# A change to a kernel

A Trainium2 kernel in Tile for eight cores. Each change is traced through the code before it is run; then its result is given, and at the end why.

## The inputs

From the reference program:

~~~python
D_MODEL = 1024
BATCH = 1
SEQ = 1024
DEPTH = 1
CHUNK = 64
Q_BLOCK = 128
PLE_DIM = 256
ROPE_THETA = 10000.0
DA_HEADS = 4
DA_QK_DIM = 64
DA_V_DIM = 128
DA_QK_W = DA_HEADS * 2 * DA_QK_DIM
DA_V_W = DA_HEADS * DA_V_DIM
ML_HEADS = 4
ML_DIM = 128
ML_W = ML_HEADS * ML_DIM
ML_CONV = 4
D_FF = 2816
FF_CONV = 3
EPS = 1e-6
IN_SIZES = (DA_QK_W, DA_QK_W, DA_V_W, 2 * ML_W, ML_W, ML_W, 2 * ML_HEADS, D_MODEL, D_MODEL)
N_IN = DA_QK_W * 2 + DA_V_W + 2 * ML_W + ML_W + ML_W + 2 * ML_HEADS + 2 * D_MODEL
kernel_name = "diffattn_mlstm_gated_hybrid_block"
_first_inputs = setup_float32
_narrow_inputs = setup_float32
~~~

The reference program's inputs, by name, type and shape, before any split over the cores:

~~~text
x: bfloat16 [1, 1024, 1024]
p: bfloat16 [1, 1, 1024, 256]
norm1_g: bfloat16 [1, 1024]
w_in: bfloat16 [1, 1024, 5640]
b_if: bfloat16 [1, 8]
conv_m_w: bfloat16 [1, 4, 1024]
lam_q1: bfloat16 [1, 64]
lam_k1: bfloat16 [1, 64]
lam_q2: bfloat16 [1, 64]
lam_k2: bfloat16 [1, 64]
da_norm_g: bfloat16 [1, 128]
ml_norm_g: bfloat16 [1, 128]
w_ya: bfloat16 [1, 512, 1024]
w_yb: bfloat16 [1, 512, 1024]
w_o: bfloat16 [1, 1024, 1024]
norm2_g: bfloat16 [1, 1024]
w_up: bfloat16 [1, 1024, 5632]
conv_f_w: bfloat16 [1, 3, 2816]
conv_f_b: bfloat16 [1, 2816]
w_down: bfloat16 [1, 2816, 1024]
w_ple: bfloat16 [1, 256, 1024]
w_pg: bfloat16 [1, 1024, 1024]
final_g: bfloat16 [1024]
~~~

## The kernel

This version passes the check below.

~~~python
import math
import numpy as np
import ml_dtypes
from concourse import mybir
import concourse.bass as bass
ACT = mybir.ActivationFunctionType
OP = mybir.AluOpType
AX = mybir.AxisListType
BF = mybir.dt.bfloat16
F32 = mybir.dt.float32
RG = [list(range(8))]
ALL8 = ("core_a", "core_b", "hbm")
EPS = 1e-6
NEG = -1.0e30
def input_shard_spec():
    return {"x": (None, ("core_a", "core_b", "hbm"), None)}
def _bf(a):
    return np.ascontiguousarray(a).astype(ml_dtypes.bfloat16)
def _tables():
    inv = 10000.0 ** (-np.arange(0, 64, 2, dtype=np.float64) / 64)
    ang = np.arange(1024)[None, :] * inv[np.arange(128) % 32][:, None]
    cs = np.concatenate([np.cos(ang), np.sin(ang)], axis=1).astype(np.float32)
    cb = np.zeros((8, 128, 450))
    for c in range(8):
        cb_ = cb[c]
        cb_[:, 449] = 1.0 if c else 0.0
        for p in range(128):
            if p % 64 < 32:
                cb_[p + 32, p] = -1.0
            else:
                cb_[p - 32, p] = 1.0
        s = np.arange(128)[:, None]
        t = np.arange(128)[None, :]
        cb_[:, 128:256] = np.where(s <= t, 0.0, NEG)
        cb_[0, 256:320] = 1
        cb_[0, 384:448] = NEG
    triu = (np.arange(128)[:, None] <= np.arange(128)[None, :])
    cf = np.concatenate([triu, np.eye(128)], axis=1).astype(np.float32)
    return cs, _bf(cb), cf
def kernel(tc, ins, outs):
    nc = tc.nc
    out = outs[0][0]
    V, S, T, G = nc.vector, nc.scalar, nc.tensor, nc.gpsimd
    SY = nc.sync
    pid = nc.partition_id()
    hid = pid % 4
    kind = pid // 4
    t_cs, t_cb, t_cf = _tables()
    I32 = mybir.dt.int32
    NE = 4
    def bc(ap, shape, axis):
        return ap.unsqueeze(axis).broadcast_to(shape)
    def exchange(dst, src, repeat=None, rearrange=None, stream=None, behind=None):
        kw = dict(stream=stream) if stream is not None else {}
        with tc.collective(replica_groups=RG, shared_outs=[dst], sems=1, **kw) as cc:
            (r,) = cc.sems
            a = dict(repeat=repeat) if repeat else dict(rearrange=rearrange)
            inc = cc.remote_dma_broadcast_einops(dst, src, remote_sem=r, **a)
            if behind:
                send = next(i for i in reversed(nc.cur_bb.bb.instructions) if "RemoteDMABroadcast" in type(i).__name__ or "Trigger" in type(i).__name__)
                with tc.issue_after(send):
                    behind()
            cc.wait_inc(r, inc, acquire=[dst])
    AG = "R p f -> S p R f"
    A2A = "R p S f -> S p R f"
    with (
        tc.tile_pool(name="cst", bufs=1) as cst,
        tc.tile_pool(name="pw", bufs=1) as pw,
    ):
        ms = tc.manual_schedule(engines={mybir.EngineType.SP})
        ms.__enter__()
        s1m = tc.tile_pool(name="s1", bufs=1)
        s1 = s1m.__enter__()
        pms = []
        def psum(name, bufs):
            m = tc.tile_pool(name=name, bufs=bufs, space=bass.MemoryType.PSUM)
            pms.append(m)
            return m.__enter__()
        w1 = s1.tile([128, 8, 128], BF, name="w1")
        w0 = s1.tile([128, 8, 136], BF, name="w0")
        w2 = s1.tile([128, 8, 128], BF, name="w2")
        w3 = s1.tile([128, 8, 128], BF, name="w3")
        cs = s1.tile([128, 2, 1024], F32, name="cs")
        W = {n: s1.tile([128, 8, 128], BF, name="w" + n) for n in ("ga", "gb")}
        pmm = psum("pmm", 3)
        ptr = psum("ptr", 2)
        psm = psum("psm", 1)
        x = ins["x"][0]
        xt = cst.tile([128, 1024], BF, name="xt")
        SY.dma_start(out=xt[:], in_=x)
        ident = cst.tile([128, 128], BF, name="ident")
        SY.dma_start(out=ident[:], in_=nc.inline_tensor(_bf(np.eye(128)), name="c_id")[:])
        g1b = s1.tile([128, 1024], BF, name="g1b")
        SY.dma_start(out=g1b[:], in_=ins["norm1_g"][0].partition_broadcast(128))
        w_in = ins["w_in"][0].rearrange("(k p) n -> p k n", p=128)
        def wload(t, c):
            SY.dma_start(out=t, in_=w_in[:, :, bass.ds(c, 128)])
        base = hid * 128 + kind * 1536
        wload(w1[:], base + 512)
        wload(w0[:, :, 0:128], base + 1024)
        SY.dma_start(out=w0[:, :, 128:136], in_=w_in[:, :, 3584:3592])
        NV = 106
        vrows = s1.tile([NV, 128], BF, name="vrows")
        SY.dma_start(out=vrows[0:66, :], in_=ins["conv_f_w"][0].rearrange("t (c p) -> (t c) p", p=128))
        SY.dma_start(out=vrows[66:88, :], in_=ins["conv_f_b"][0].rearrange("(c p) -> c p", p=128))
        SY.dma_start(out=vrows[88:96, :], in_=ins["norm2_g"][0].rearrange("(c p) -> c p", p=128))
        SY.dma_start(out=vrows[96:100, :], in_=ins["conv_m_w"][0][:, bass.ds(hid * 128, 128)])
        SY.dma_start(out=vrows[100:104, :], in_=ins["conv_m_w"][0][:, bass.ds(hid * 128 + 512, 128)])
        SY.dma_start(out=vrows[104:105, :], in_=ins["da_norm_g"][:, :])
        SY.dma_start(out=vrows[105:106, :], in_=ins["ml_norm_g"][:, :])
        cb = cst.tile([128, 450], BF, name="cb")
        rotm, mmask, half, dmask, flag = cb[:, 0:128], cb[:, 128:256], cb[0:1, 256:384], cb[0:1, 384:448], cb[:, 448:450].bitcast(F32)
        bif = s1.tile([128, 8], BF, name="bif")
        lamt = s1.tile([1, 4, 64], BF, name="lamt")
        cf = s1.tile([128, 256], F32, name="cf")
        triut, idf = cf[:, 0:128], cf[:, 128:256]
        cosk, sink = cs[:, 0, :], cs[:, 1, :]
        onesf = cst.tile([128, 128], F32, name="onesf")
        V.memset(onesf[:], 1.0)
        onesbb = cst.tile([128, 128], BF, name="onesbb")
        V.memset(onesbb[:], 1.0)
        RS = 1.0 / 16
        def rsqrt(y, x, n):
            t = cst.tile([128, 132], F32, name="rsq_t", bufs=1) if n > 4 else cst.tile([128, 4], F32, name="rsq_s", bufs=4)
            t = t[:, 0:n]
            V.tensor_scalar(y.bitcast(I32), x.bitcast(I32), -0.5, 1597463007.0, OP.mult, OP.add)
            for c in (-3.0, -12.0):
                if n == 1:
                    V.scalar_tensor_tensor(t, y, x, y, OP.mult, OP.mult)
                else:
                    V.tensor_tensor(t, y, x, OP.mult)
                    V.tensor_tensor(t, t, y, OP.mult)
                V.scalar_tensor_tensor(y, t, c, y, OP.add, OP.mult)
        junk = s1.tile([128, 1024], BF, name="junk", tag="P0", bufs=2)
        ss = s1.tile([128, 1], F32, name="ss1")
        S.activation(ss[:], onesf[:, 0:1], ACT.Square)
        sb = s1.tile([128, 1], F32, name="sb1")
        S.activation(junk[:, 0:512], xt[:, 0:512], ACT.Square, scale=0.5, accum_out=ss[:])
        V.tensor_tensor_reduce(out=junk[:, 512:1024], in0=xt[:, 512:1024], in1=xt[:, 512:1024], scale=0.25, scalar=256 * EPS, op0=OP.mult, op1=OP.add, accum_out=sb[:])
        hm = s1.tile([128, 1040], BF, name="hm")
        ptx = psm.tile([128, 512], F32, name="sm")
        for k in range(8):
            T.matmul(ptx[:, 2 * k:2 * k + 2], xt[:, k * 128:(k + 1) * 128], ident[:, 126:128], start=True, stop=True)
        V.tensor_tensor(ss[:], ss[:], sb[:], OP.add)
        rs1 = s1.tile([128, 1], F32, name="rs1")
        rsqrt(rs1[:], ss[:], 1)
        hs = s1.tile([128, 1024], BF, name="hs", tag="Wc", bufs=2)
        pt = ptr.tile([128, 8, 128], BF, name="pt")
        hf = s1.tile([128, 256], F32, name="hf", tag="P1", bufs=2)
        S.mul(hf[:], xt[:, 768:1024], rs1[:])
        G.tensor_tensor(hs[:, 768:1024], hf[:], g1b[:, 768:1024], OP.mult)
        for sl in (slice(0, 384), slice(384, 768)):
            V.scalar_tensor_tensor(hs[:, sl], xt[:, sl], rs1[:], g1b[:, sl], OP.mult, OP.mult)
        pt2 = ptr.tile([128, 8, 128], BF, name="pt")
        for k in range(8):
            lastt = T.transpose((pt, pt2)[k // 4][:, k % 4, :], hs[:, k * 128:(k + 1) * 128], ident[:])
        V.tensor_copy(hm[:, 0:512], pt[:, 0:4, :].rearrange("p k t -> p (k t)"))
        lasth = S.copy(hm[:, 512:1024], pt2[:, 0:4, :].rearrange("p k t -> p (k t)"))
        S.copy(hm[:, 1024:1040], ptx[:, 0:16])
        hTx = s1.tile([128, 8, 1040], BF, name="hT")
        hT = hTx[:, :, 0:1024].rearrange("p r (k t) -> p r k t", t=128)
        exchange(hTx[:], hm[:], repeat=AG)
        V.tensor_copy(w2[0:1, 0, 0:2], hm[0:1, 511:513])
        wload(w2[:], base)
        SY.dma_start(out=bif[:], in_=ins["b_if"][0].partition_broadcast(128))
        SY.dma_start(out=cb[:], in_=nc.inline_tensor(t_cb, name="c_cb")[bass.ds(pid, 1)].rearrange("o p f -> (o p) f"))
        SY.dma_start(out=cs[:].rearrange("p a b -> p (a b)"), in_=nc.inline_tensor(t_cs, name="c_cs")[:])
        SY.dma_start(out=cf[:], in_=nc.inline_tensor(t_cf, name="c_cf")[:])
        for n, k in enumerate(("lam_q1", "lam_k1", "lam_q2", "lam_k2")):
            SY.dma_start(out=lamt[:, n, :], in_=ins[k][:, :])
        wload(w3[:], hid * 128 + 3072)
        wload(W["ga"][:], pid * 128 + 3592)
        wload(W["gb"][:], pid * 128 + 4616)
        pp = cst.tile([128, 256], BF, name="pp")
        SY.dma_start(out=pp[:], in_=ins["p"][0, 0][bass.ds(pid * 128, 128), :])
        wy = pw.tile([128, 8, 1024], BF, name="wy")
        G.tensor_copy(wy[0:1, 0, 0:1], hTx[0:1, 0, 0:1])
        SY.dma_start(out=wy[:, 0:4, :], in_=ins["w_ya"][0].rearrange("(k p) n -> p k n", p=128))
        SY.dma_start(out=wy[:, 4:8, :], in_=ins["w_yb"][0].rearrange("(k p) n -> p k n", p=128))
        wo = pw.tile([128, 8, 1024], BF, name="wo")
        SY.dma_start(out=wo[:], in_=ins["w_o"][0].rearrange("(k p) n -> p k n", p=128))
        w_up = ins["w_up"][0].rearrange("(k p) n -> p k n", p=128)
        wff = []
        def ffload(pool, g, tag, after=None):
            u = pool.tile([128, 2, 8, 256], BF, name=f"wu{g}", tag=f"wu{tag}")
            if after is not None:
                G.tensor_copy(u[0:1, 0, 0, 0:1], after[0:1, 0, 0:1])
            SY.dma_start(out=u[:, 0], in_=w_up[:, :, g * 256:(g + 1) * 256])
            SY.dma_start(out=u[:, 1], in_=w_up[:, :, 2816 + g * 256:2816 + (g + 1) * 256])
            d = pool.tile([128, 2, 1024], BF, name=f"wd{g}", tag=f"wd{tag}")
            SY.dma_start(out=d[:], in_=ins["w_down"][0][g * 256:(g + 1) * 256, :].rearrange("(k p) n -> p k n", p=128))
            wff.append((u, d))
        for g in range(NE):
            ffload(pw, g, g)
        fgb = cst.tile([128, 1024], BF, name="fgb")
        SY.dma_start(out=fgb[:], in_=ins["final_g"][:].partition_broadcast(128))
        vec = cst.tile([128, NV], F32, name="vec")
        pv = pmm.tile([128, 1024], BF, name="mm")
        xT = cst.tile([128, 8, 132], BF, name="xT")
        pt = pmm.tile([128, 8, 128], BF, name="mm")
        with tc.issue_after(lastt.ins):
            T.transpose(pv[:, 0:NV], vrows[:], ident[0:NV, 0:NV])
            for k in range(8):
                T.transpose(pt[:, k, :], xt[:, k * 128:(k + 1) * 128], ident[:])
        with tc.issue_after(lasth.ins):
            S.copy(xT[:, :, 2:130], pt[:])
        V.tensor_copy(vec[:], pv[:, 0:NV])
        p = pmm.tile([128, 512], F32, name="mm")
        for _ in range(13):
            T.matmul(p[:], hm[:, 0:128], hm[:, 0:512], start=True, stop=True)
        def all_tok(k, c):
            return hT[:, 4 * c:4 * c + 4, k, :]
        def proj(pool, name, w, c):
            p = pool.tile([128, 512], F32, name=name)
            for k in range(8):
                T.matmul(p[:], w[:, k, 0:128], all_tok(k, c), start=(k == 0), stop=(k == 7))
            return p
        oX = cst.tile([128, 8, 130], BF, name="oX")
        rX = cst.tile([128, 8, 130], BF, name="rX")
        gst = cst.tile([128, 8, 2, 130], BF, name="gst")
        rgt = cst.tile([128, 8, 2, 130], BF, name="rgt")
        rg = [rgt[:, :, n, :] for n in range(2)]
        V.memset(oX[:, 0, 0:2], 0.0)
        V.memset(gst[:, 0, :, 0:2], 0.0)
        def merge_gates(pmm):
            for n, w in enumerate((W["ga"], W["gb"])):
                for c in range(2):
                    p = proj(pmm, "mm", w, c)
                    S.activation(gst[:, 4 * c:4 * c + 4, n, 2:130], p[:].rearrange("p (b t) -> p b t", t=128), ACT.Tanh, scale=0.5)
            V.tensor_copy(gst[:, 1:8, :, 0:2], gst[:, 0:7, :, 128:130])
        def attention(psc, pwt, pmm, psm):
            def scb():
                return psc.tile([128, 512], F32, name="sc")
            kT = s1.tile([128, 1024], BF, name="kT")
            qT = s1.tile([128, 1024], BF, name="qT")
            gda = s1.tile([128, 1], F32, name="gda")
            V.tensor_scalar(gda[:], vec[:, 104:105], 0.8, None, OP.mult)
            def rope(ps, dst, c):
                sl = slice(c * 512, (c + 1) * 512)
                zb = s1.tile([128, 512], BF, name="zb", bufs=2)
                S.copy(zb[:], ps[:])
                pr = psm.tile([128, 512], F32, name="sm")
                T.matmul(pr[:], rotm, zb[:], start=True, stop=True)
                t1 = s1.tile([128, 512], F32, name="t1", tag="P0", bufs=2)
                t2 = s1.tile([128, 512], F32, name="t2", tag="P1", bufs=2)
                V.tensor_tensor(t1[:], ps[:], cosk[:, sl], OP.mult)
                last = V.tensor_tensor(t2[:], pr[:], sink[:, sl], OP.mult)
                G.tensor_tensor(dst[:, sl], t1[:], t2[:], OP.add)
                return last
            for c in range(2):
                rope(proj(psc, "sc", w1, c), kT, c)
            for c in (1, 0):
                lastr = rope(proj(psc, "sc", w2, c), qT, c)
            vA = s1.tile([128, 8, 128], BF, name="vD")
            for h in range(2):
                p = pmm.tile([128, 512], F32, name="mm")
                for t in range(4):
                    for k in range(8):
                        T.matmul(p[:, t * 128:(t + 1) * 128], hT[:, 4 * h + t, k, :], w0[:, k, 0:128], start=(k == 0), stop=(k == 7))
                S.copy(vA[:, 4 * h:4 * h + 4, :], p[:].rearrange("p (t e) -> p t e", t=4))
            lp = s1.tile([1, 2, 64], F32, name="lp")
            with tc.issue_after(lastr.ins):
                V.tensor_tensor(lp[:, 0, :], lamt[:, 0, :], lamt[:, 1, :], OP.mult)
                V.tensor_tensor(lp[:, 1, :], lamt[:, 2, :], lamt[:, 3, :], OP.mult)
            ls = s1.tile([1, 2], F32, name="ls")
            V.tensor_reduce(ls[:], lp[:], AX.X, OP.add)
            le = s1.tile([1, 2], F32, name="le")
            S.activation(le[:], ls[:], ACT.Exp)
            nl = s1.tile([1, 1], F32, name="nl")
            V.tensor_tensor(nl[:], le[:, 1:2], le[:, 0:1], OP.subtract)
            V.tensor_scalar(nl[:], nl[:], -0.2, None, OP.add)
            pl = psm.tile([128, 512], F32, name="sm")
            T.matmul(pl[:, 0:1], onesf[0:1, :], nl[:], start=True, stop=True)
            nlam = s1.tile([128, 1], F32, name="nlam")
            V.tensor_copy(nlam[:], pl[:, 0:1])
            def da_tile(b, ls, n):
                ext = 128 * (b + 1)
                cuts = [(c0, min(ext, c0 + 512)) for c0 in range(0, ext, 512)]
                Ps = []
                for m in range(2):
                    qs = qT[64 * m:64 * m + 64, b * 128:(b + 1) * 128]
                    mx = s1.tile([128, 2], F32, name="mx", bufs=3)
                    ps = []
                    for i, (c0, c1) in enumerate(cuts):
                        p = scb()
                        T.matmul(p[:, 0:c1 - c0], qs, kT[64 * m:64 * m + 64, c0:c1], start=True, stop=c1 != ext)
                        if c1 == ext:
                            T.matmul(p[:, c1 - c0 - 64:c1 - c0], half, dmask, start=False, stop=True)
                        V.tensor_reduce(mx[:, i:i + 1], p[:, 0:c1 - c0], AX.X, OP.max)
                        ps.append(p)
                    nm = s1.tile([128, 1], F32, name="nm", bufs=3)
                    if len(cuts) == 2:
                        V.tensor_scalar(nm[:], mx[:, 0:1], mx[:, 1:2], -0.125, OP.max, OP.mult)
                    else:
                        V.tensor_scalar(nm[:], mx[:, 0:1], -0.125, None, OP.mult)
                    P = s1.tile([128, 1024], BF, name=f"P{m}", bufs=2)
                    for i, (c0, c1) in enumerate(cuts):
                        S.activation(P[:, c0:c1], ps[i][:, 0:c1 - c0], ACT.Exp, bias=nm[:], scale=0.125, accum_out=ls[:, i, m, n:n + 1])
                    Ps.append(P)
                return b, ext, Ps
            def da_mix(b, ext, Ps, ls, n):
                if ext > 512:
                    V.tensor_tensor(ls[:, 0, :, n], ls[:, 0, :, n], ls[:, 1, :, n], OP.add)
                r1 = s1.tile([128, 1], F32, name="r1", bufs=2)
                V.reciprocal(r1[:], ls[:, 0, 1, n:n + 1])
                V.scalar_tensor_tensor(r1[:], ls[:, 0, 0, n:n + 1], nlam[:], r1[:], OP.mult, OP.mult)
                dm = s1.tile([128, 128], BF, name="dm", bufs=2)
                V.tensor_scalar(dm[:], ident[:], r1[:], None, OP.mult)
                return dm
            def da_av(b, ext, Ps, dm, pO):
                nk = ext // 128
                WT = s1.tile([128, 8, 128], BF, name="WT", bufs=2)
                for k0 in range(0, nk, 4):
                    n = min(4, nk - k0)
                    pt = pwt.tile([128, 4, 128], F32, name="wt")
                    for j in range(n):
                        kb = slice((k0 + j) * 128, (k0 + j + 1) * 128)
                        T.matmul(pt[:, j, :], Ps[0][:, kb], ident[:], start=True, stop=False)
                        T.matmul(pt[:, j, :], Ps[1][:, kb], dm[:], start=False, stop=True)
                    (V.tensor_copy if k0 else S.copy)(WT[:, k0:k0 + n, :], pt[:, 0:n, :])
                for kb in range(nk):
                    T.matmul(pO, WT[:, kb, :], vA[:, kb, :], start=(kb == 0), stop=(kb == nk - 1))
            def da_norm(b, pO, ls):
                sq = s1.tile([128, 256], F32, name="sqda")
                ss = s1.tile([128, 2], F32, name="ssda", bufs=2)
                for n in range(2):
                    S.activation(sq[:, n * 128:(n + 1) * 128], pO[:, n * 128:(n + 1) * 128], ACT.Square, scale=1.0 / math.sqrt(128.0), accum_out=ss[:, n:n + 1])
                e2 = s1.tile([128, 2], F32, name="e2", bufs=2)
                V.scalar_tensor_tensor(e2[:], ls[:, 0, 0, :], EPS, ls[:, 0, 0, :], OP.mult, OP.mult)
                V.tensor_tensor(ss[:], ss[:], e2[:], OP.add)
                rsqrt(e2[:], ss[:], 2)
                pa = pwt.tile([128, 8, 128], BF, name="wt")
                for n in range(2):
                    ao = s1.tile([128, 128], BF, name="ao", bufs=2)
                    V.tensor_scalar(ao[:], pO[:, n * 128:(n + 1) * 128], e2[:, n:n + 1], RS, OP.mult, OP.mult)
                    T.transpose(pa[:, n, :], ao[:], ident[:])
                S.mul(oX[:, b:b + 2, 2:130], pa[:, 0:2, :], gda[:])
            with tc.high_priority():
                tiles = {}
                lss = {}
                pO = None
                def rest(c):
                    nonlocal pO
                    ls = lss[c // 2]
                    if c % 2:
                        pO = psm.tile([128, 512], F32, name="sm")
                    b, ext, Ps = tiles[c]
                    da_av(b, ext, Ps, da_mix(b, ext, Ps, ls, c % 2), pO[:, (c % 2) * 128:(c % 2) * 128 + 128])
                    if c % 2 == 0:
                        da_norm(c, pO, ls)
                for b in range(7, -1, -1):
                    if b % 2:
                        lss[b // 2] = s1.tile([128, 2, 2, 2], F32, name="ls2", bufs=3)
                    tiles[b] = da_tile(b, lss[b // 2], b % 2)
                    if b < 7:
                        rest(b + 1)
                rest(0)
                V.tensor_copy(oX[:, 1:8, 0:2], oX[:, 0:7, 128:130])
            merge_gates(pmm)
        def mlstm(psc, ptr, pmm, psm):
            def scb():
                return psc.tile([128, 512], F32, name="sc")
            gmlh = s1.tile([128, 1], F32, name="gmlh")
            V.tensor_scalar(gmlh[:], vec[:, 105:106], 0.5, None, OP.mult)
            dg = s1.tile([128, 8, 128], BF, name="dg")
            for t in range(8):
                V.tensor_scalar(dg[:, t, :], ident[:], vec[:, 96 + t:97 + t], None, OP.mult)
            zk = s1.tile([128, 1028], BF, name="zk")
            zq = s1.tile([128, 1028], BF, name="zq")
            V.memset(zk[:, 0:3], 0.0)
            V.memset(zq[:, 0:3], 0.0)
            vA = s1.tile([128, 8, 130], BF, name="vA")
            V.memset(vA[:, :, 128:130], 1.0)
            gl = s1.tile([128, 8, 8], F32, name="gl")
            for t0 in range(0, 8, 3):
                n = min(8, t0 + 3) - t0
                p = pmm.tile([128, 512], F32, name="mm")
                for t in range(n):
                    for k in range(8):
                        T.matmul(p[:, t * 136:(t + 1) * 136], hT[:, t0 + t, k, :], w0[:, k, :], start=(k == 0), stop=(k == 7))
                pv = p[:, 0:n * 136].rearrange("p (t e) -> p t e", e=136)
                S.copy(vA[:, t0:t0 + n, 0:128], pv[:, :, 0:128])
                V.tensor_tensor(gl[:, t0:t0 + n, :], pv[:, :, 128:136], bc(bif[:], [128, n, 8], 1), OP.add)
            a_sb = s1.tile([128, 8], F32, name="a_sb")
            Wt = s1.tile([128, 8, 128], BF, name="Wt")
            wkb = s1.tile([128, 8], F32, name="wkb")
            dec = s1.tile([128, 8], F32, name="dec")
            wie = s1.tile([128, 2, 8], F32, name="wie")
            gi = s1.tile([128, 8], F32, name="gi")
            gf = s1.tile([128, 8], F32, name="gf")
            with tc.high_priority():
                V.tensor_copy(gi[:], gl[:, :, bass.ds(hid, 1)].rearrange("p t o -> p (t o)"))
                V.tensor_copy(gf[:], gl[:, :, bass.ds(hid + 4, 1)].rearrange("p t o -> p (t o)"))
                na = s1.tile([128, 8], F32, name="na")
                V.scalar_tensor_tensor(na[:], gf[:], -1.0, gf[:], OP.mult, OP.min)
                ex = s1.tile([128, 8], F32, name="ex")
                S.activation(ex[:], na[:], ACT.Exp)
                sp = s1.tile([128, 8], F32, name="sp")
                S.activation(sp[:], ex[:], ACT.Ln, bias=1.0)
                lf = s1.tile([128, 8], F32, name="lf")
                V.scalar_tensor_tensor(lf[:], gf[:], 0.0, sp[:], OP.min, OP.subtract)
                LP = s1.tile([128, 9], F32, name="LP")
                V.memset(LP[:, 0:1], 0.0)
                V.tensor_tensor_scan(LP[:, 1:9], onesf[:, 0:8], lf[:], 0.0, OP.mult, OP.add)
                pb = psm.tile([128, 512], F32, name="sm")
                T.matmul(pb[:, 0:8], triut, lf[:], start=True, stop=False)
                T.matmul(pb[:, 0:8], onesf[:], LP[:, 0:8], start=False, stop=True)
                V.tensor_tensor(a_sb[:], gi[:], pb[:, 0:8], OP.subtract)
                Bs = s1.tile([128, 8], F32, name="Bs")
                V.tensor_copy(Bs[:], pb[:, 0:8])
                pr = psm.tile([128, 512], F32, name="sm")
                T.matmul(pr[0:8, 0:128], a_sb[:], idf, start=True, stop=True)
                T.matmul(pr[0:8, 128:256], Bs[:], idf, start=True, stop=True)
                ab8 = s1.tile([8, 256], F32, name="ab8")
                V.tensor_copy(ab8[:], pr[0:8, 0:256])
                m8 = s1.tile([8, 128], F32, name="m8")
                V.tensor_tensor_scan(m8[:], ab8[:, 0:128], ab8[:, 0:128], 0.0, OP.max, OP.max)
                pr = psm.tile([128, 512], F32, name="sm")
                T.matmul(pr[0:1, 0:8], m8[:, 127:128], idf[0:8, 0:8], start=True, stop=True)
                mc = s1.tile([1, 9], F32, name="mc")
                V.memset(mc[:, 0:1], 0.0)
                V.tensor_tensor_scan(mc[:, 1:9], onesf[0:1, 0:8], pr[0:1, 0:8], 0.0, OP.mult, OP.max)
                pr = psm.tile([128, 512], F32, name="sm")
                T.matmul(pr[0:8, 0:1], mc[:, 0:8], onesf[0:1, 0:1], start=True, stop=True)
                T.matmul(pr[:, 8:17], onesf[0:1, :], mc[:], start=True, stop=True)
                mcb = s1.tile([128, 17], F32, name="mcb")
                V.tensor_copy(mcb[0:8, 9:10], pr[0:8, 0:1])
                V.tensor_copy(mcb[:, 0:9], pr[:, 8:17])
                dk = s1.tile([128, 2, 8], F32, name="dk")
                V.tensor_tensor(dk[:, 0], mcb[:, 0:8], mcb[:, 1:9], OP.subtract)
                V.tensor_tensor(dk[:, 1], a_sb[:], mcb[:, 1:9], OP.subtract)
                S.activation(dec[:], dk[:, 0], ACT.Exp)
                S.activation(wkb[:], dk[:, 1], ACT.Exp)
                mo = s1.tile([8, 128], F32, name="mo")
                V.tensor_scalar(mo[:], m8[:], mcb[0:8, 9:10], None, OP.max)
                mdi = s1.tile([8, 8, 128], F32, name="mdi")
                V.tensor_tensor(mdi[:], bc(mo[:], [8, 8, 128], 1), bc(idf[0:8, 0:8], [8, 8, 128], 2), OP.mult)
                for c in range(2):
                    pM = psm.tile([128, 512], F32, name="sm")
                    T.matmul(pM[:], onesf[0:8, :], mdi[:, 4 * c:4 * c + 4].rearrange("o b i -> o (b i)"), start=True, stop=True)
                    wa = s1.tile([128, 4, 128], F32, name="wa", tag="P0", bufs=2)
                    V.tensor_tensor(wa[:], bc(a_sb[:, 4 * c:4 * c + 4], [128, 4, 128], 2), pM[:].rearrange("p (b i) -> p b i", b=4), OP.subtract)
                    G.tensor_tensor(wa[:], wa[:], bc(mmask, [128, 4, 128], 1), OP.add)
                    S.activation(Wt[:, 4 * c:4 * c + 4], wa[:], ACT.Exp)
                u = s1.tile([8, 2, 128], F32, name="u8")
                V.tensor_scalar(u[:, 0], mo[:], mcb[0:8, 9:10], -1.0, OP.subtract, OP.mult)
                V.scalar_tensor_tensor(u[:, 1], mo[:], -1.0, ab8[:, 128:256], OP.mult, OP.subtract)
                V.tensor_scalar(u[:, 1], u[:, 1], math.log(4.0 * math.sqrt(128.0)), 40.0, OP.add, OP.min)
                S.activation(u[:], u[:], ACT.Exp)
                pr = psm.tile([128, 512], F32, name="sm")
                for q in range(2):
                    T.matmul(pr[:, 8 * q:8 * q + 8], u[:, q, :], idf[0:8, 0:8], start=True, stop=True)
                V.tensor_copy(wie[:].rearrange("p a b -> p (a b)"), pr[:, 0:16])
            kc = s1.tile([128, 1024], BF, name="kc", tag="g1b")
            qc = s1.tile([128, 1024], BF, name="qc")
            for z, w in ((zk, w1), (zq, w2)):
                for c in range(2):
                    p = proj(pmm, "mm", w, c)
                    S.copy(z[:, 3 + c * 512:515 + c * 512], p[:])
            for z, y, o in ((zk, kc, 4), (zq, qc, 0)):
                for c in range(2):
                    p = pmm.tile([128, 512], F32, name="mm")
                    for t in range(4):
                        T.matmul(p[:], dg[:, o + t, :], z[:, c * 512 + t:c * 512 + t + 512], start=(t == 0), stop=(t == 3))
                    tk = s1.tile([128, 512], BF, name="tk", bufs=2)
                    S.activation(tk[:], p[:], ACT.Tanh, scale=0.5)
                    V.scalar_tensor_tensor(y[:, c * 512:(c + 1) * 512], tk[:], 1.0, p[:], OP.add, OP.mult)
            so = s1.tile([128, 8, 128], BF, name="so")
            for c in range(2):
                p = proj(pmm, "mm", w3, c)
                to = s1.tile([128, 512], BF, name="tk", bufs=2)
                S.activation(to[:], p[:], ACT.Tanh, scale=0.5)
                V.tensor_scalar(so[:, 4 * c:4 * c + 4].rearrange("p b i -> p (b i)"), to[:], 1.0, gmlh[:], OP.add, OP.mult)
            KW = s1.tile([128, 1040], BF, name="KW", tag="hm")[:, 0:1024].rearrange("p (b t) -> p b t", t=128)
            SW = s1.tile([128, 8, 128], BF, name="SW")
            hh = s1.tile([128, 8, 132], F32, name="hh")
            Cb = s1.tile([128, 8, 130], BF, name="Cb")
            V.memset(Cb[:, 0, :], 0.0)
            with tc.high_priority():
                pKT = ptr.tile([128, 8, 128], BF, name="pt")
                for b in range(8):
                    T.transpose(pKT[:, b, :], kc[:, b * 128:(b + 1) * 128], ident[:])
                V.tensor_tensor(KW, pKT[:], bc(wkb[:], [128, 8, 128], 2), OP.mult)
                for c in range(2):
                    pS = scb()
                    for b in range(4):
                        o = (4 * c + b) * 128
                        T.matmul(pS[:, b * 128:(b + 1) * 128], kc[:, o:o + 128], qc[:, o:o + 128], start=True, stop=True)
                    V.tensor_tensor(SW[:, 4 * c:4 * c + 4], pS[:].rearrange("p (b i) -> p b i", b=4), Wt[:, 4 * c:4 * c + 4], OP.mult)
                prev = None
                for b0 in range(0, 7, 3):
                    pc = scb()
                    for b in range(b0, min(7, b0 + 3)):
                        o = (b - b0) * 129
                        T.matmul(pc[:, o:o + 129], KW[:, b, :], vA[:, b, 0:129], start=True, stop=True)
                        C = s1.tile([128, 129], F32, name="C", bufs=3)
                        if prev is None:
                            V.tensor_copy(C[:], pc[:, o:o + 129])
                        else:
                            V.scalar_tensor_tensor(C[:], prev[:], dec[:, b:b + 1], pc[:, o:o + 129], OP.mult, OP.add)
                        S.copy(Cb[:, b + 1, 0:129], C[:])
                        prev = C
                for c in range(2):
                    bs = slice(4 * c, 4 * c + 4)
                    mv = s1.tile([128, 4, 2], F32, name="mv", bufs=2)
                    for b in range(4 * c, 4 * c + 4):
                        pi = scb()
                        T.matmul(pi[:, 0:129], SW[:, b, :], vA[:, b, 0:129], start=True, stop=True)
                        T.matmul(pi[:, 129:258], qc[:, b * 128:(b + 1) * 128], Cb[:, b, 0:129], start=True, stop=True)
                        et = s1.tile([128, 129], F32, name="et", bufs=2)
                        S.mul(et[:], pi[:, 129:258], wie[:, 0, b:b + 1])
                        V.tensor_tensor(hh[:, b, 0:129], et[:], pi[:, 0:129], OP.add)
                        st = s1.tile([128, 6], F32, name="st", bufs=2)
                        V.bn_stats(st[:], hh[:, b, 0:128])
                        V.bn_aggr(mv[:, b % 4, :], st[:])
                    D = s1.tile([128, 4], F32, name="D", bufs=2)
                    den = hh[:, bs, 128]
                    V.scalar_tensor_tensor(D[:], den, -1.0, den, OP.mult, OP.max)
                    V.tensor_tensor(D[:], D[:], wie[:, 1, bs], OP.max)
                    D2 = s1.tile([128, 4], F32, name="D2", bufs=2)
                    V.scalar_tensor_tensor(D2[:], D[:], EPS, D[:], OP.mult, OP.mult)
                    V.tensor_tensor(D2[:], mv[:, :, 1], D2[:], OP.add)
                    V.tensor_scalar(D2[:], D2[:], 256.0, None, OP.mult)
                    rsqrt(D[:], D2[:], 4)
                    ph = ptr.tile([128, 8, 128], BF, name="pt")
                    for b in range(4):
                        hmn = s1.tile([128, 128], BF, name="hmn", bufs=2)
                        V.tensor_scalar(hmn[:], hh[:, 4 * c + b, 0:128], mv[:, b, 0:1], D[:, b:b + 1], OP.subtract, OP.mult)
                        T.transpose(ph[:, b, :], hmn[:], ident[:])
                    V.tensor_tensor(oX[:, bs, 2:130], ph[:, 0:4, :], so[:, bs], OP.mult)
                V.tensor_copy(oX[:, 1:8, 0:2], oX[:, 0:7, 128:130])
            merge_gates(pmm)
        for m in reversed(pms):
            m.__exit__(None, None, None)
        pms.clear()
        E = mybir.EngineType
        for arm in tc.Switch({e: kind for e in (E.PE, E.Activation, E.DVE, E.Pool)}, 2):
            if arm == 0:
                attention(psum("psc", 4), psum("pwt", 2), psum("pmm", 1), psum("psm", 1))
            else:
                mlstm(psum("qsc", 3), psum("qtr", 1), psum("qmm", 2), psum("qsm", 1))
            for m in reversed(pms):
                m.__exit__(None, None, None)
            pms.clear()
        V.tensor_scalar(xT[:, :, 0:2], hTx[:, bass.ds((pid + 7) % 8, 1), 1024:1040].rearrange("p o (k t) -> p (o k) t", t=2), flag, None, OP.mult)
        exchange(rX[:], oX[:], rearrange=A2A, stream="m")
        exchange(rgt[:].rearrange("p r n f -> p r (n f)"), gst[:].rearrange("p s n f -> p s (n f)"), rearrange=A2A, stream="g")
        s1m.__exit__(None, None, None)
        with (
            tc.tile_pool(name="late", bufs=1, reuse_waits="tile") as late,
            tc.tile_pool(name="pb", bufs=6, space=bass.MemoryType.PSUM) as pb,
            tc.tile_pool(name="pd", bufs=2, space=bass.MemoryType.PSUM) as pd,
        ):
            NL = 9
            for g in range(NE, NL):
                ffload(late, g, g, rgt[:, :, 0, :] if g == NE + 2 else None)
            wple = late.tile([128, 2, 1024], BF, name="wple")
            SY.dma_start(out=wple[:], in_=ins["w_ple"][0].rearrange("(k p) n -> p k n", p=128))
            def bank():
                return pb.tile([128, 512], F32, name="b")
            def dbank():
                return pd.tile([128, 512], F32, name="d")
            def w130(t):
                return t[:, 0:390].rearrange("p (d t) -> p d t", t=130)
            dsl = [(0, 3), (3, 6), (6, 8)]
            ys = []
            for h0 in (0, 4):
                bs = []
                for lo, hi in dsl:
                    b = bank()
                    for d in range(lo, hi):
                        for h in range(4):
                            T.matmul(b[:, (d - lo) * 130:(d - lo + 1) * 130], wy[:, h0 + h, d * 128:(d + 1) * 128], rX[:, h0 + h, :], start=(h == 0), stop=(h == 3))
                    bs.append(b)
                ys.append(bs)
            pT = cst.tile([128, 2, 128], BF, name="pT")
            ph = pd.tile([128, 1024], BF, name="d")
            for k in range(2):
                T.transpose(ph[:, k * 128:(k + 1) * 128], pp[:, k * 128:(k + 1) * 128], ident[:])
            S.copy(pT[:].rearrange("p k t -> p (k t)"), ph[:, 0:256])
            mg = late.tile([128, 8, 130], BF, name="mg")
            for i, (lo, hi) in enumerate(dsl):
                m1 = late.tile([128, 3, 130], BF, name="m1", bufs=2)
                m2 = late.tile([128, 3, 130], BF, name="m2", bufs=2)
                n = hi - lo
                V.scalar_tensor_tensor(m1[:, 0:n], rg[0][:, lo:hi, :], 1.0, w130(ys[0][i])[:, 0:n], OP.add, OP.mult)
                V.scalar_tensor_tensor(m2[:, 0:n], rg[1][:, lo:hi, :], 1.0, w130(ys[1][i])[:, 0:n], OP.add, OP.mult)
                V.tensor_tensor(mg[:, lo:hi, :], m1[:, 0:n], m2[:, 0:n], OP.add)
            wpg = pw.tile([128, 8, 1024], BF, name="wpg", tag="wy")
            SY.dma_start(out=wpg[:], in_=ins["w_pg"][0].rearrange("(k p) n -> p k n", p=128))
            ob = [dbank(), dbank(), bank()]
            for d in range(8):
                for k in range(8):
                    T.matmul(ob[d // 3][:, (d % 3) * 130:(d % 3) * 130 + 130], wo[:, k, d * 128:(d + 1) * 128], mg[:, k, :], start=(k == 0), stop=(k == 7))
            x1 = late.tile([128, 8, 132], F32, name="x1")
            x1b = late.tile([128, 8, 132], BF, name="x1b")
            sqs = late.tile([128, 8, 130], BF, name="sqs")
            for i, (lo, hi) in enumerate(dsl):
                n = hi - lo
                V.scalar_tensor_tensor(x1[:, lo:hi, 0:130], w130(ob[i])[:, 0:n], 0.5, xT[:, lo:hi, 0:130], OP.mult, OP.add)
                V.tensor_tensor(x1b[:, lo:hi, 0:130], x1[:, lo:hi, 0:130], bc(vec[:, 88 + lo:88 + hi], [128, n, 130], 2), OP.mult)
                S.activation(sqs[:, lo:hi, :], x1[:, lo:hi, 0:130], ACT.Square, scale=1.0 / 32)
            pss = bank()
            for k in range(8):
                T.matmul(pss[:, 0:130], onesbb[:], sqs[:, k, :], start=(k == 0), stop=(k == 7))
            rsb = late.tile([128, 132], F32, name="rsb")
            se = late.tile([128, 130], F32, name="se")
            V.tensor_scalar(se[:], pss[:, 0:130], EPS, 256.0, OP.add, OP.mult)
            rsqrt(rsb[:, 0:130], se[:], 130)
            def two(ap):
                return ap[:, 2:130]
            rs2 = late.tile([128, 128], BF, name="rs2")
            V.tensor_copy(rs2[:], two(rsb[:]))
            dn = [dbank(), dbank()]
            def up(g):
                wu, wd = wff[g]
                pa = bank()
                pg_ = bank()
                for t in range(2):
                    for k in range(8):
                        T.matmul(pa[:, t * 130:(t + 1) * 130], wu[:, 0, k, t * 128:(t + 1) * 128], x1b[:, k, 0:130], start=(k == 0), stop=(k == 7))
                for t in range(2):
                    for k in range(8):
                        T.matmul(pg_[:, t * 128:(t + 1) * 128], wu[:, 1, k, t * 128:(t + 1) * 128], two(x1b[:, k, :]), start=(k == 0), stop=(k == 7))
                ab = late.tile([128, 2, 132], BF, name="ab", bufs=3)
                V.tensor_tensor(ab[:, :, 0:130], pa[:, 0:260].rearrange("p (t n) -> p t n", t=2), bc(rsb[:, 0:130], [128, 2, 130], 1), OP.mult)
                cv = late.tile([128, 2, 128], BF, name="cv", bufs=3)
                for t in range(2):
                    f = 2 * g + t
                    av = ab[:, t, :]
                    V.tensor_scalar(cv[:, t], av[:, 0:128], vec[:, f:f + 1], vec[:, 66 + f:67 + f], OP.mult, OP.add)
                    V.scalar_tensor_tensor(cv[:, t], av[:, 1:129], vec[:, 22 + f:23 + f], cv[:, t], OP.mult, OP.add)
                    V.scalar_tensor_tensor(cv[:, t], av[:, 2:130], vec[:, 44 + f:45 + f], cv[:, t], OP.mult, OP.add)
                ge = late.tile([128, 2, 128], BF, name="ge", bufs=3)
                S.activation(ge[:].rearrange("p t n -> p (t n)"), cv[:].rearrange("p t n -> p (t n)"), ACT.Gelu_apprx_tanh)
                gr = late.tile([128, 2, 128], F32, name="gr", bufs=3)
                V.tensor_tensor(gr[:], pg_[:, 0:256].rearrange("p (t n) -> p t n", t=2), bc(rs2[:], [128, 2, 128], 1), OP.mult)
                ff = late.tile([128, 2, 128], BF, name="ff", bufs=3)
                G.tensor_tensor(ff[:], ge[:], gr[:], OP.mult)
                return g, wd, ff
            def down(g, wd, ff):
                for t in range(2):
                    for d in range(8):
                        T.matmul(dn[d // 4][:, (d % 4) * 128:(d % 4 + 1) * 128], wd[:, t, d * 128:(d + 1) * 128], ff[:, t, :], start=(g == 0 and t == 0 and d % 4 == 0), stop=(g == 10 and t == 1 and d % 4 == 3))
            pend = []
            for g in range(11):
                pend.append(up(g))
                if len(pend) > 2:
                    down(*pend.pop(0))
                    if len(wff) < 11:
                        ffload(pw if g - 2 < NE else late, len(wff), g - 2)
            pl_ = [bank(), bank()]
            for d in range(8):
                for k in range(2):
                    T.matmul(pl_[d // 4][:, (d % 4) * 128:(d % 4 + 1) * 128], wple[:, k, d * 128:(d + 1) * 128], pT[:, k, :], start=(k == 0), stop=(k == 1))
            for a in pend:
                down(*a)
            x2 = late.tile([128, 8, 128], F32, name="x2")
            x2b = late.tile([128, 8, 128], BF, name="x2b")
            x1v = x1[:, :, 2:130]
            for c in range(2):
                dsl_ = slice(4 * c, 4 * c + 4)
                V.tensor_tensor(x2[:, dsl_], dn[c][:].rearrange("p (d i) -> p d i", d=4), x1v[:, dsl_], OP.add)
                S.copy(x2b[:, dsl_], x2[:, dsl_])
            x3b = late.tile([128, 8, 130], BF, name="x3b", tag="mg")[:, :, 0:128]
            sq3 = late.tile([128, 8, 130], BF, name="sq3", tag="sqs")[:, :, 0:128]
            ptf = pb.tile([128, 1024], BF, name="b")
            pgs = [bank(), bank()]
            for c in range(2):
                for d in range(4 * c, 4 * c + 4):
                    for k in range(8):
                        T.matmul(pgs[c][:, (d % 4) * 128:(d % 4 + 1) * 128], wpg[:, k, d * 128:(d + 1) * 128], x2b[:, k, :], start=(k == 0), stop=(k == 7))
            pss = bank()
            for c in range(2):
                dsl_ = slice(4 * c, 4 * c + 4)
                tp = late.tile([128, 512], BF, name="tp", bufs=2)
                S.activation(tp[:], pgs[c][:], ACT.Tanh, scale=0.5)
                u3 = late.tile([128, 512], F32, name="u3", bufs=1)
                V.scalar_tensor_tensor(u3[:], tp[:], 1.0, pl_[c][:], OP.add, OP.mult)
                V.scalar_tensor_tensor(x3b[:, dsl_], u3[:].rearrange("p (d t) -> p d t", d=4), 0.5, x2[:, dsl_], OP.mult, OP.add)
                S.activation(sq3[:, dsl_], x3b[:, dsl_], ACT.Square, scale=1.0 / 32)
                for d in range(4 * c, 4 * c + 4):
                    T.transpose(ptf[:, d * 128:(d + 1) * 128], x3b[:, d, :], ident[:])
                for d in range(4 * c, 4 * c + 4):
                    T.matmul(pss[:, 0:1], sq3[:, d, :], onesbb[:, 0:1], start=(d == 0), stop=(d == 7))
            sf = late.tile([128, 1], F32, name="sf")
            V.tensor_scalar(sf[:], pss[:, 0:1], EPS, 256.0, OP.add, OP.mult)
            rf = late.tile([128, 1], F32, name="rf")
            rsqrt(rf[:], sf[:], 1)
            r6 = pw.tile([128, 8, 1024], BF, name="r6", tag="wo")
            for c in range(2):
                o = late.tile([128, 512], BF, name="o", bufs=2)
                V.scalar_tensor_tensor(o[:], ptf[:, c * 512:(c + 1) * 512], rf[:], fgb[:, c * 512:(c + 1) * 512], OP.mult, OP.mult)
                exchange(r6[:, :, c * 512:(c + 1) * 512], o[:], repeat=AG)
                ov = out.rearrange("(r i) d -> i r d", i=128)
                for s in range(2):
                    (SY if s else S).dma_start(out=ov[64 * s:64 * s + 64, :, c * 512:(c + 1) * 512], in_=r6[64 * s:64 * s + 64, :, c * 512:(c + 1) * 512])
        ms.__exit__(None, None, None)
~~~

## The check

Each version is built for the chip and then run in the instruction-level simulator with its race detector on. The run must end, and the outputs must be finite and agree with the reference within bounds. A version can fail by a data race, a semaphore race, a deadlock, NaN or inf, wrong values, a read of memory that it has not written, or a refusal by the build. The simulator fills memory that was never written with NaN and refuses most reads of bytes that still belong to an earlier tile. Tile gives a tile its slot at its first write; tiles of one tag take their slots in the order in which the code first writes them, while other ready work may be reordered; a deadlock over slots is found when the kernel is built.

## Change 1, to the kernel above

~~~diff
--- before.py
+++ after.py
@@ -195,19 +195,22 @@
         fgb = cst.tile([128, 1024], BF, name="fgb")
         SY.dma_start(out=fgb[:], in_=ins["final_g"][:].partition_broadcast(128))
         vec = cst.tile([128, NV], F32, name="vec")
-        pv = pmm.tile([128, 1024], BF, name="mm")
         xT = cst.tile([128, 8, 132], BF, name="xT")
         pt = pmm.tile([128, 8, 128], BF, name="mm")
         with tc.issue_after(lastt.ins):
-            T.transpose(pv[:, 0:NV], vrows[:], ident[0:NV, 0:NV])
             for k in range(8):
                 T.transpose(pt[:, k, :], xt[:, k * 128:(k + 1) * 128], ident[:])
         with tc.issue_after(lasth.ins):
             S.copy(xT[:, :, 2:130], pt[:])
-        V.tensor_copy(vec[:], pv[:, 0:NV])
-        p = pmm.tile([128, 512], F32, name="mm")
-        for _ in range(13):
-            T.matmul(p[:], hm[:, 0:128], hm[:, 0:512], start=True, stop=True)
+        def warm(pool):
+            p = pool.tile([128, 512], F32, name="mm")
+            for _ in range(13):
+                T.matmul(p[:], hm[:, 0:128], hm[:, 0:512], start=True, stop=True)
+        def vectors(pool, name):
+            pv = pool.tile([128, 1024], BF, name=name)
+            T.transpose(pv[:, 0:NV], vrows[:], ident[0:NV, 0:NV])
+            V.tensor_copy(vec[:], pv[:, 0:NV])
+            V.tensor_scalar(xT[:, :, 0:2], hTx[:, bass.ds((pid + 7) % 8, 1), 1024:1040].rearrange("p o (k t) -> p (o k) t", t=2), flag, None, OP.mult)
         def all_tok(k, c):
             return hT[:, 4 * c:4 * c + 4, k, :]
         def proj(pool, name, w, c):
@@ -233,8 +236,7 @@
                 return psc.tile([128, 512], F32, name="sc")
             kT = s1.tile([128, 1024], BF, name="kT")
             qT = s1.tile([128, 1024], BF, name="qT")
-            gda = s1.tile([128, 1], F32, name="gda")
-            V.tensor_scalar(gda[:], vec[:, 104:105], 0.8, None, OP.mult)
+            warm(pmm)
             def rope(ps, dst, c):
                 sl = slice(c * 512, (c + 1) * 512)
                 zb = s1.tile([128, 512], BF, name="zb", bufs=2)
@@ -258,6 +260,7 @@
                     for k in range(8):
                         T.matmul(p[:, t * 128:(t + 1) * 128], hT[:, 4 * h + t, k, :], w0[:, k, 0:128], start=(k == 0), stop=(k == 7))
                 S.copy(vA[:, 4 * h:4 * h + 4, :], p[:].rearrange("p (t e) -> p t e", t=4))
+            gda = s1.tile([128, 1], F32, name="gda")
             lp = s1.tile([1, 2, 64], F32, name="lp")
             with tc.issue_after(lastr.ins):
                 V.tensor_tensor(lp[:, 0, :], lamt[:, 0, :], lamt[:, 1, :], OP.mult)
@@ -273,6 +276,9 @@
             T.matmul(pl[:, 0:1], onesf[0:1, :], nl[:], start=True, stop=True)
             nlam = s1.tile([128, 1], F32, name="nlam")
             V.tensor_copy(nlam[:], pl[:, 0:1])
+            with tc.issue_after(lastr.ins):
+                vectors(pwt, "wt")
+                V.tensor_scalar(gda[:], vec[:, 104:105], 0.8, None, OP.mult)
             def da_tile(b, ls, n):
                 ext = 128 * (b + 1)
                 cuts = [(c0, min(ext, c0 + 512)) for c0 in range(0, ext, 512)]
@@ -360,11 +366,7 @@
         def mlstm(psc, ptr, pmm, psm):
             def scb():
                 return psc.tile([128, 512], F32, name="sc")
-            gmlh = s1.tile([128, 1], F32, name="gmlh")
-            V.tensor_scalar(gmlh[:], vec[:, 105:106], 0.5, None, OP.mult)
-            dg = s1.tile([128, 8, 128], BF, name="dg")
-            for t in range(8):
-                V.tensor_scalar(dg[:, t, :], ident[:], vec[:, 96 + t:97 + t], None, OP.mult)
+            warm(pmm)
             zk = s1.tile([128, 1028], BF, name="zk")
             zq = s1.tile([128, 1028], BF, name="zq")
             V.memset(zk[:, 0:3], 0.0)
@@ -380,7 +382,14 @@
                         T.matmul(p[:, t * 136:(t + 1) * 136], hT[:, t0 + t, k, :], w0[:, k, :], start=(k == 0), stop=(k == 7))
                 pv = p[:, 0:n * 136].rearrange("p (t e) -> p t e", e=136)
                 S.copy(vA[:, t0:t0 + n, 0:128], pv[:, :, 0:128])
-                V.tensor_tensor(gl[:, t0:t0 + n, :], pv[:, :, 128:136], bc(bif[:], [128, n, 8], 1), OP.add)
+                lastg = V.tensor_tensor(gl[:, t0:t0 + n, :], pv[:, :, 128:136], bc(bif[:], [128, n, 8], 1), OP.add)
+            with tc.issue_after(lastg.ins):
+                vectors(ptr, "pt")
+                gmlh = s1.tile([128, 1], F32, name="gmlh")
+                V.tensor_scalar(gmlh[:], vec[:, 105:106], 0.5, None, OP.mult)
+                dg = s1.tile([128, 8, 128], BF, name="dg")
+                for t in range(8):
+                    V.tensor_scalar(dg[:, t, :], ident[:], vec[:, 96 + t:97 + t], None, OP.mult)
             a_sb = s1.tile([128, 8], F32, name="a_sb")
             Wt = s1.tile([128, 8, 128], BF, name="Wt")
             wkb = s1.tile([128, 8], F32, name="wkb")
@@ -471,7 +480,7 @@
                 to = s1.tile([128, 512], BF, name="tk", bufs=2)
                 S.activation(to[:], p[:], ACT.Tanh, scale=0.5)
                 V.tensor_scalar(so[:, 4 * c:4 * c + 4].rearrange("p b i -> p (b i)"), to[:], 1.0, gmlh[:], OP.add, OP.mult)
-            KW = s1.tile([128, 1040], BF, name="KW", tag="hm")[:, 0:1024].rearrange("p (b t) -> p b t", t=128)
+            KW = s1.tile([128, 1024], BF, name="KW", tag="Wc", bufs=2).rearrange("p (b t) -> p b t", t=128)
             SW = s1.tile([128, 8, 128], BF, name="SW")
             hh = s1.tile([128, 8, 132], F32, name="hh")
             Cb = s1.tile([128, 8, 130], BF, name="Cb")
@@ -542,7 +551,6 @@
             for m in reversed(pms):
                 m.__exit__(None, None, None)
             pms.clear()
-        V.tensor_scalar(xT[:, :, 0:2], hTx[:, bass.ds((pid + 7) % 8, 1), 1024:1040].rearrange("p o (k t) -> p (o k) t", t=2), flag, None, OP.mult)
         exchange(rX[:], oX[:], rearrange=A2A, stream="m")
         exchange(rgt[:].rearrange("p r n f -> p r (n f)"), gst[:].rearrange("p s n f -> p s (n f)"), rearrange=A2A, stream="g")
         s1m.__exit__(None, None, None)
~~~

### Trace

1. Hunks in order.
 - Outer section: the `vrows` transpose, the `vec` copy and the 13 dummy matmuls leave it and become `warm(pool)` and `vectors(pool, name)`. `vectors` also takes the write of `xT[:, :, 0:2]`. Outer tag `mm` (3 slots) keeps only `pt`.
 - `attention`: `gda` is no longer computed at the top; `warm(pmm)` stands there.
 - `attention`: `gda` is declared after the `vA` loop.
 - `attention`: after `nlam`, `vectors(pwt, "wt")` and the `gda` op run under `issue_after(lastr.ins)`.
 - `mlstm`: `gmlh` and `dg` leave the top; `warm(pmm)` stands there.
 - `mlstm`: `lastg` names the `gl` add; `vectors(ptr, "pt")`, `gmlh` and `dg` follow it.
 - `KW` moves from tag `hm` to tag `Wc` with `bufs=2`.
 - The `xT[:, :, 0:2]` write after the Switch is removed.

2. Who writes `vec` before its first read? The outer write is gone, so every core must pass through `vectors`. `tc.Switch(..., 2)` has arms 0 and 1, and `kind = pid // 4` is 0 for cores 0-3 and 1 for cores 4-7. Arm 0 calls `vectors(pwt, "wt")`; arm 1 calls `vectors(ptr, "pt")`. Each copies all 106 columns with `V.tensor_copy(vec[:], pv[:, 0:NV])`.
 Reads in arm 0: `vec[:, 104:105]` for `gda`, one line later. In arm 1: `vec[:, 105:106]` and `vec[:, 96 + t:97 + t]`, after the call. Later reads, `vec[:, 88 + lo:88 + hi]` and the `f` columns, follow the Switch. `vec` lives in `cst`, which outlives both arms. No core reaches a read unwritten.

3. `gda`, `gmlh` and `dg` moved. Does any reader now precede the write? `gda` is read in `da_norm`, called from `rest`, traced after the block. `gmlh` is read in the `so` loop, and `dg[:, o + t, :]` in the convolution loop; both are traced after `vectors`. All three Python names are bound in their function before use, and Tile orders the reads after the writes.

4. PSUM slots of the new tiles. `pv` is [128, 1024] bf16, 2048 bytes, one bank.
 - Arm 0, `pwt`, tag `wt`, 2 slots: first writes run `pv`, then the first `pt` of `da_av(7)`, then the second for `k0 = 4`. The second reuse takes the slot of `pv`, released once `vec` is copied. For its data, that copy needs only the transpose, hence `vrows` and `ident`, which are DMA loads. Nothing in it needs a later `wt` tile.
 - Arm 1, `qtr`, tag `pt`, 1 slot: `pv`, then `pKT`, then `ph` for `c = 0` and `c = 1`. `pKT` transposes `kc`, which needs `dg`, which needs `vec`, so `pv` is drained before `pKT` is wanted even under `high_priority`.
 Banks total 4+2+1+1 = 8 and 3+1+2+1 = 7, unaltered.

5. The warm tile. `p` takes tag `mm` in `pmm` (1 slot in arm 0, 2 in arm 1). Its 13 matmuls each have `start=True, stop=True` and nobody reads it, so its release hangs on PE alone. In arm 0 the next `mm` tile is the `vA` product for `h = 0`, also a PE write. In arm 1, `p` takes one slot and the three `t0` trips (0, 3, 6) rotate behind it. The first matmul can start before the gather lands. Could it hit a bank still read by the outer `pt` copy into `xT`, since the outer pools were closed? Tile puts releases on all accessors, and that copy is an accessor of `pt`. Any such overlap would be ordered.

6. Does `hm` stay alive for the warm reads? It has tag `hm`, one slot, and the only other claimant was `KW`. With `KW` gone to `Wc`, nothing overwrites `hm` until `s1` closes after the Switch. The exchange only reads it.

7. `KW` in `Wc`. That tag was declared by `hs` with `bufs=2`: 2048 bytes per slot, two slots. `hs` takes the first, `KW` the second or a freed one. `KW` is [128, 1024] bf16, 2048 bytes, so `s1` does not grow; the `hm` slot stays 2080 for `hm`. First-write order is `hs`, then `KW`, with no third tile, so no wait can cycle.
 The form changed from `tile[:, 0:1024].rearrange` to `tile.rearrange`. Is that a call the tile object has? A tensor handle is reshaped directly this way in Bass; no printed line calls it on a pool tile. `KW` is then used as `V.tensor_tensor(KW, ...)` and `KW[:, b, :]`, which need an access pattern of [128, 8, 128]. This stays as a small open risk.

8. The moved `xT` write. It reads `hTx[:, bass.ds((pid + 7) % 8, 1), 1024:1040]` on the Vector engine. `hTx` is filled by the exchange with `acquire=[dst]`, before the arms, and `s1` is open. `flag` is `cb[:, 448:450]`, loaded by DMA before the Switch. Destination columns 0:2 do not overlap the scalar engine's 2:130. The only reader, `xT[:, lo:hi, 0:130]`, is after the Switch, and both arms write. Shapes are [128, 8, 2] on both sides.
 Is a register index legal within an arm? `gl[:, :, bass.ds(hid, 1)]` already does that on the same engine in arm 1. The new point is one expression evaluated in two arms; if the builder reused a register computed only in arm 0, arm 1 would read a register that its path never wrote. The printed lines do not show such reuse.

9. Order edges. `issue_after(lastr.ins)` and `issue_after(lastg.ins)` add edges only from Vector instructions in the block to an earlier Vector instruction of the same arm. Inside are the `vec` copy, the `xT` op and the scalings; `T.transpose` gets none. `lastg` after the loop is the `t0 = 6` add, traced before the block. The `gl` add needs `hT`, `w0` and `bif`, none derived from `vec`. `lastr` needs `qT`'s projection and `sink`, likewise free of `vec`. All edges point backward, so there is no cycle.

10. Sync-queue waits. No DMA waited on `vec` or `pv`. Late-pool loads that reuse `s1` bytes now wait for the arms' reads of `vrows`, `hm` and `hTx`, which are accessors of those tiles; these finish without any late load.

11. Operands: the transpose reads SBUF [106, 128] bf16 with a [106, 106] identity into bf16 PSUM, and the copy has one PSUM input. The same-engine chain `vec` to scalar operand `vec[:, 104:105]` on the Vector engine is unsafe without a semaphore, per the Trainium skill's VectorE page; Tile emits that wait.

12. Weighing: no step reached a failure. The riskiest new access is the `hTx` read by `bass.ds((pid + 7) % 8, 1)` inside both arms, closed by `cc.wait_inc(r, inc, acquire=[dst])` before the Switch. The direct `rearrange` on a tile comes next, with a build refusal as its possible failure. The forecast is that the version passes.

Verdict before the run: it passes the check (chance of passing: 78 in 100).

### Result

The version passed the check.

## Why change 1 passed

A near version deadlocked:

~~~text
concourse.bass_interp.DeadlockException: Deadlock detected!
Tile KW_1256 (needed by I-1270, InstTensorTensor from kernel.py::492) is waiting for a slot of tag 'hm' of pool 's1' (bufs=1); all of that tag's slots are held by hm_159.
If the tiles on a line above must be live at the same time, raise bufs= for their tag or give some of them another tag.
Core 0, ins I-1284, InstMatmult from kernel.py::504 deadlocked waiting for instruction I-1270, InstTensorTensor from kernel.py::492 to complete in instruction I-1284
Core 0, ins I-1286, InstTensorCopy from kernel.py::507 deadlocked waiting for instruction I-1284, InstMatmult from kernel.py::504 to complete in instruction I-1286
[cut]
~~~

From that version to this one:

~~~diff
--- before.py
+++ after.py
@@ -481,5 +481,5 @@
                 S.activation(to[:], p[:], ACT.Tanh, scale=0.5)
                 V.tensor_scalar(so[:, 4 * c:4 * c + 4].rearrange("p b i -> p (b i)"), to[:], 1.0, gmlh[:], OP.add, OP.mult)
-            KW = s1.tile([128, 1040], BF, name="KW", tag="hm")[:, 0:1024].rearrange("p (b t) -> p b t", t=128)
+            KW = s1.tile([128, 1024], BF, name="KW", tag="Wc", bufs=2).rearrange("p (b t) -> p b t", t=128)
             SW = s1.tile([128, 8, 128], BF, name="SW")
             hh = s1.tile([128, 8, 132], F32, name="hh")
~~~

The change moves the dummy matmuls that read `hm[:, 0:128]` and `hm[:, 0:512]` out of the common part into `warm(pmm)`, called in both Switch arms. That lengthens the life of `hm`, whose tag has one slot. In the earlier kernel the 13 matmuls stood before the Switch, so `hm` could be released before `KW` of `mlstm` claimed tag `hm`.

The near version kept `KW` on `tag="hm"`. Its message says that `KW_1256` waits for a slot of tag 'hm' (bufs=1) and that `hm_159` holds it; I-1270, the tensor op that needs `KW`, never runs, and I-1284 and I-1286 queue behind it. The warm reads in `mlstm` need nothing from `KW`, so they are not what waits. Likely the release of `hm`, a tile from outside the Switch with readers in both arms, falls after the join, while the join needs the arm that holds `KW`; the message does not name that release.

The line `tag="Wc", bufs=2` prevents this. `hs` is the only other `Wc` tile, its last readers are the transposes before the Switch, and there are two slots. Likewise `kc` reuses `g1b` inside the arm, and no arm reads `g1b`.

The deciding rule, a tile keeps its slot until all its accessors are done and, for a tile from outside the Switch with readers in both arms, likely until after the join, is how Tile generates a tile's release; the message itself shows only that `hm_159` still held the one slot.

On a chip. No chip run of this version is shown, and a pass in the simulator leaves that open.

The trace in hindsight. Steps 6 and 7 decided it: "With `KW` gone to `Wc`, nothing overwrites `hm`", and two slots serve `hs` and `KW` alone, so "no wait can cycle". Recounted: 2048 bytes for `hs` and `KW`, 2080 for `hm`, banks 8 and 7. The trace did not ask why `KW` had to leave `hm`, and ranked the `hTx` read as riskiest instead. The pass settles two doubts left open in steps 7 and 8: the build accepts `.rearrange` called on the tile itself, and `bass.ds((pid + 7) % 8, 1)` gives right values in both arms. Both concern builder behaviour that the printed lines do not show.

To carry over. When a read of an outer tile moves into Switch arms, list every tile of that tag first written inside an arm: with one slot, as with `hm` here, the later tile can wait for ever, so check that it has another slot or a tag whose readers end before the Switch.
